# A change to a kernel

A Trainium2 kernel in raw Bass. Each change is traced through the code before it is run; then its result is given, and at the end why.

## The inputs

From the reference program:

~~~python
D_MODEL = 1024
BATCH = 1
SEQ = 512
DEPTH = 1
DEC_BATCH = 1
DEC_SEQ = 64
PAST_LEN = 512
CHUNK = 64
SSM_WIDTH = D_MODEL
SSM_GROUP = 16
SSM_GROUPS = SSM_WIDTH // SSM_GROUP
SSM_STATE = 64
N_HEADS = 16
HEAD_DIM = 64
N_KV_HEADS = 4
Q_PER_KV = N_HEADS // N_KV_HEADS
ATT_WIDTH = N_HEADS * HEAD_DIM
KV_WIDTH = N_KV_HEADS * HEAD_DIM
WINDOW = 128
WIN_CHUNKS = WINDOW // CHUNK
N_MEM = 256
X_HEADS = 4
X_HEAD_DIM = D_MODEL // X_HEADS
X_WIDTH = X_HEADS * X_HEAD_DIM
D_FF = 4 * D_MODEL
EPS = 1e-6
NEG_INF = -1e30
OFF_Q = SSM_WIDTH
OFF_K = OFF_Q + ATT_WIDTH
OFF_V = OFF_K + KV_WIDTH
OFF_GS = OFF_V + KV_WIDTH
OFF_GA = OFF_GS + D_MODEL
IN_WIDTH = OFF_GA + D_MODEL
kernel_name = "hybrid_s5_swa_streaming_step"
~~~

The reference program's inputs, by name, type and shape:

~~~text
x_prompt: float32 [1, 512, 1024]
x_sample: float32 [1, 64, 1024]
mem_prompt: float32 [1, 256, 1024]
cache_win_k: float32 [1, 1, 128, 4, 64]
cache_win_v: float32 [1, 1, 128, 4, 64]
state_ssm_re: float32 [1, 1, 64, 64]
state_ssm_im: float32 [1, 1, 64, 64]
cache_mem_k: float32 [1, 1, 256, 4, 256]
cache_mem_v: float32 [1, 1, 256, 4, 256]
norm_mix_pre: float32 [1, 1024]
norm_mix_post: float32 [1, 1024]
w_in: float32 [1, 1024, 4608]
ssm_a_re: float32 [1, 64, 64]
ssm_a_im: float32 [1, 64, 64]
ssm_log_dt: float32 [1, 64]
ssm_b_re: float32 [1, 64, 64, 16]
ssm_b_im: float32 [1, 64, 64, 16]
ssm_c_re: float32 [1, 64, 16, 64]
ssm_c_im: float32 [1, 64, 16, 64]
ssm_d: float32 [1, 1024]
w_glu: float32 [1, 1024, 1024]
attn_sinks: float32 [1, 16]
p_ssm: float32 [1, 1024, 1024]
p_att: float32 [1, 1024, 1024]
w_out: float32 [1, 1024, 1024]
norm_x_pre: float32 [1, 1024]
norm_x_post: float32 [1, 1024]
norm_mem: float32 [1, 1024]
w_xq: float32 [1, 1024, 1024]
w_xk: float32 [1, 1024, 1024]
w_xv: float32 [1, 1024, 1024]
w_xo: float32 [1, 1024, 1024]
norm_ff_pre: float32 [1, 1024]
norm_ff_post: float32 [1, 1024]
w_ff1: float32 [1, 1024, 4096]
w_ff2: float32 [1, 4096, 1024]
~~~

## The kernel

This version passes the check below. Parts that the changes do not touch are left out, as marked.

~~~python
import math
from contextlib import ExitStack
import concourse.bass as bass
from concourse import mybir
F32 = mybir.dt.float32
F32R = mybir.dt.float32r
I32 = mybir.dt.int32
ACT = mybir.ActivationFunctionType
ALU = mybir.AluOpType
AX = mybir.AxisListType
P = 128
D = 1024
KT = D // P
TP, TS = 512, 64
TT = TP + TS
# ... lines 16 to 20 left out
KV = NKV * HD
PAIRS = 32
SB = 4
NB = TT // SB
NBP = TP // SB
PB = 4
MAGIC = 1.5 * 2.0 ** 23
TWO_PI = 2 * math.pi
C1 = 6.28125
C2 = 0.0019350051879882812
C3 = TWO_PI - C1 - C2
T_Z, T_PATT, T_GLU, T_PSSM, T_WOUT = 0, 36, 44, 52, 60
T_XK, T_XV, T_XQ, T_XO, T_FF = 68, 76, 84, 92, 100
# ... lines 34 to 41 stand in the diff
class Chain:
    def __init__(self, eng, sem):
        self.eng, self.sem, self.base, self.k, self.i, self.per = eng, sem, 0, 0, None, 0
# ... lines 45 to 48 left out
    def enter(self, i, first, per):
        self.base += self.k - first * per
        self.k, self.i, self.per, self.first = 0, i, per, first
    def leave(self, end):
        assert self.k == self.per, (self.k, self.per)
        self.base += end * self.per
        self.k, self.i = 0, None
def build(nc, a):
    ds = bass.ds
    ctx = ExitStack()
    with ctx:
# ... lines 60 to 70 left out
        ident = at(0, "ident", [P, P])
        ones = at(512, "ones", [P, P])
        gains = at(1024, "gains", [P, 64])
        eps = at(1280, "eps", [P, 1])
        halfpi = at(1312, "halfpi", [P, 1])
        sink = at(1344, "sink", [P, 8])
        cidx = at(1376, "cidx", [P, NB])
        cmask = at(1952, "cmask", [P, NB])
        fin = at(2528, "fin", [P, 2, PAIRS, 2])
        init = at(3040, "init", [P, 2, PAIRS])
# ... lines 81 to 96 left out
        sq = at(N0, "sq", [P, 2, TT])
        raw = at(N0 + 2 * TT * 4, "raw", [P, 2, TT])
# ... lines 99 to 110 left out
        def nxt(name, shape, dt=F32):
            n = 4
            for s in shape[1:]:
                n *= s
            r = at(off[0], name, shape, dt)
            off[0] += (n + 31) // 32 * 32
            return r
# ... lines 118 to 139 stand in the diff
        npwi = at(N0 + 4 * TT * 4 + 1024, "npwi", [P, 5, PAIRS])
        thl = at(N0 + 4 * TT * 4 + 1664, "thl", [P, 3, PAIRS])
        earg = raw
# ... lines 143 to 146 left out
        vp = nxt("vp", [P, 9, KV])
        bias = nxt("bias", [P, 8, 192])
# ... lines 149 to 156 left out
        kout = nxt("kout", [P, 2, KV])
        fout = nxt("fout", [PAIRS, 4, P])
# ... lines 159 to 162 left out
        bH = at(S0, "bH", [P, KT, TT], F32R)
        bL = at(S0 + KT * TT * 4, "bL", [P, KT, TT], F32R)
# ... lines 165 to 183 left out
        gp = ctx.enter_context(nc.psum_tensor("gp", [P, 4, 512], F32))
        sp_ = ctx.enter_context(nc.psum_tensor("sp", [P, 4, 512], F32))
        x_copy = nc.dram_tensor("x_scratch", (P, KT * TT), F32).ap()
# ... lines 187 to 192 stand in the diff
        x_spilled = sem("x_spilled")
        x_back = sem("x_back")
        v_read = sem("v_read")
# ... lines 196 to 208 left out
        state_stored = sem("state_stored")
# ... lines 210 to 213 left out
        evac_act = sem("evac_act")
        evac_dve = sem("evac_dve")
        in_h = sem("in_h")
        in_l = sem("in_l")
        raw_ready = sem("raw_ready")
# ... lines 219 to 247 left out
        tab_ps = sem("tab_ps")
        xtab_cp = sem("xtab_cp")
        toep_cp = sem("toep_cp")
# ... lines 251 to 257 stand in the diff
        y_evac = sem("y_evac")
        gelu_done = sem("gelu_done")
        fin_ps = sem("fin_ps")
        fin_cp = sem("fin_cp")
        va_ps = sem("va_ps")
        va_cp = sem("va_cp")
# ... lines 264 to 320 left out
        def _(sp):
# ... lines 322 to 325 left out
            for i, (t0, n) in enumerate(tok):
                src = a["x_prompt"][0, t0:t0 + n, :] if i < 4 else a["x_sample"][0]
# ... lines 328 to 333 left out
            for i, name in enumerate(("ssm_a_re", "ssm_a_im", None, "state_ssm_re", "state_ssm_im")):
                if name:
                    src = a[name][0] if len(a[name].shape) == 3 else a[name][0, 0]
# ... lines 337 to 353 left out
            for t0, name in ((T_PATT, "p_att"), (T_GLU, "w_glu"), (T_PSSM, "p_ssm"), (T_WOUT, "w_out"), (T_XK, "w_xk"),
                             (T_XV, "w_xv"), (T_XQ, "w_xq"), (T_XO, "w_xo")):
                for j in range(8):
                    load_w(t0 + j, j % 2, w_of[name][:, :, j * P:(j + 1) * P])
                    if t0 == T_PATT and j >= 3:
                        load_gate = j - 3
                        if load_gate == 0:
# ... lines 361 to 363 left out
                            sp.wait_ge(y_ps, 8)
# ... lines 365 to 390 left out
            for h in range(2):
# ... lines 392 to 394 left out
                sp.dma_start(a["y_sample"][0][:, c], yst[0:TS, 4, c]).then_inc(stored, 16)
            sp.wait_ge(stored, 16 * 6)
            sp.wait_ge(state_stored, 16 * 8)
            sp.wait_ge(mem_stored, 16 * 2)
        @block.gpsimd
        def _(pool):
# ... lines 401 to 405 left out
            seq(g.tensor_scalar(cmask[:], cidx[:], 1.0, 0.0, ALU.min, ALU.add))
            seq(g.memset(ident[:], 0.0))
            g.affine_select(out=ident[:], in_=ident[:], compare_op=ALU.not_equal, fill=1.0, base=0,
# ... lines 409 to 415 stand in the diff
            def phase_args(m):
                sh = [P, PB, NB]
                th = bk(thl[:, 0, ds(PB * m, PB)], sh)
                tl = bk(thl[:, 1, ds(PB * m, PB)], sh)
                ci = cidx[:].unsqueeze(1).broadcast_to(sh)
                e0 = earg[:, 0].rearrange("p (j c) -> p j c", j=PB)
                e1 = earg[:, 1].rearrange("p (j c) -> p j c", j=PB)
# ... lines 423 to 427 left out
                g.tensor_tensor(e0, e0, e1, ALU.add).then_inc(earg_ready, 1)
            def in_table(m):
                pool.wait_ge(tab_ps, m)
                sh = [P, PB, SB, 16]
                for c, (f0, f1, op) in enumerate(((0, 1, ALU.subtract), (1, 0, ALU.add))):
                    for i, (f, b) in enumerate(((f0, 0), (f1, 1))):
                        fa = fb[:, f, :, ds(PB * m, PB)].rearrange("p s j -> p j s").unsqueeze(3).broadcast_to(sh)
                        ba = btab[:, b, :, ds(PB * m, PB)].rearrange("p k j -> p j k").unsqueeze(2).broadcast_to(sh)
                        last = g.tensor_tensor(prod[:, i, :, 0:SB, :], fa, ba, ALU.mult)
# ... lines 437 to 448 stand in the diff
                    for i, (f, b) in enumerate((f0, f1)):
                        fa = f[:, :, ds(PB * m, PB)].rearrange("p s j -> p j s").unsqueeze(3).broadcast_to(sh)
                        ca = ctab[:, b, ds(PB * m, PB), :].unsqueeze(2).broadcast_to(sh)
                        last = g.tensor_tensor(prod[:, i], fa, ca, ALU.mult)
# ... lines 453 to 458 left out
                last.then_inc(tab_ready, 1)
                pool.wait_ge(tab_ready, m + 1)
# ... lines 461 to 476 stand in the diff
            pool.wait_ge(in_h, KT)
            phase_args(0)
            for m in range(PAIRS // PB):
# ... lines 480 to 487 stand in the diff
                    phase_args(m + 1)
            pool.wait_ge(gemm_done, T_PATT)
            for j in range(2):
                r = slice(64 * j, 64 * j + 64)
# ... lines 492 to 494 left out
            for half in range(2):
                there = slice(64 - 64 * half, 128 - 64 * half)
                g.tensor_copy(kx[64 * half:64 * half + 64], z[there, 16:18, :]).then_inc(kx_ready, 1)
                pool.wait_ge(kx_ready, half + 1)
            pool.wait_ge(va_cp, 6)
            for half in range(2):
                there = slice(64 - 64 * half, 128 - 64 * half)
                g.tensor_copy(ksx[64 * half:64 * half + 64], ks[there]).then_inc(kx_ready, 1)
                pool.wait_ge(kx_ready, half + 3)
            def sum_squares(n):
                for k in range(1, KT):
                    pool.wait_ge(sq_ready, SQUARES[n] + k + 1)
                    g.tensor_tensor(acc[:], acc[:], sq[:, k % 2], ALU.add).then_inc(sq_used, 1)
# ... lines 508 to 511 left out
            for k in range(KT):
                pool.wait_ge(x_part, k + 1)
                g.tensor_tensor(x[:, k, :], x[:, k, :], raw[:, k % 2, :], ALU.add).then_inc(x_done, 1)
# ... lines 515 to 518 left out
        def _(act):
            seq = Chain(act, act_seq)
            s_ = nc.scalar
            def split_h(t, j):
                w, s = j % 2, j % 4
                act.wait_ge(w_loaded[w], 8 * (t - w) + 16)
                if not isinstance(t, int) or t >= 4:
                    act.wait_ge(gemm_done, t - 3)
                s_.activation(wH[s][:], wraw[w][:], ACT.Copy).then_inc(wh_done, 1)
            def result(j):
                return gp[:, 2 * (j % 2):2 * (j % 2) + 2, 0:HT]
# ... lines 530 to 540 left out
            def row_h(i):
                t0, n = tok[i]
# ... lines 543 to 546 left out
                last.then_inc(xh_done, 1) if i < 4 else last.then_inc(in_h, KT)
# ... lines 548 to 550 left out
            s_.activation(gains[:], sp_[:, 3, 0:64], ACT.Copy).then_inc(g_cp, 1)
# ... lines 552 to 559 left out
            def square(n, src, k):
                if k == 0:
                    if n > 1:
                        act.wait_ge(sum_ps, n - 1)
                    s_.activation(acc[:], src, ACT.Square).then_inc(sq_ready, 1)
                else:
                    if k > 2:
                        act.wait_ge(sq_used, ADDS[n] + k - 2)
                    s_.activation(sq[:, k % 2], src, ACT.Square).then_inc(sq_ready, 1)
            def square_for_pe(src, k):
                if k >= 2:
                    act.wait_ge(x4_used, k - 1)
                s_.activation(sq[:, k % 2], src, ACT.Square).then_inc(sq_ready, 1)
# ... lines 573 to 576 left out
            def keep_rstd(n, i):
                act.wait_ge(rstd_ps, n)
                s_.activation(halves(rs[:]), sp_[:, 0:2, 0:HT], ACT.Copy).then_inc(rs_ready, 1)
            def cut_x(gain, k):
                s_.activation(aH[:, k, :], x[:, k, :], ACT.Copy, scale=gains[:, 8 * gain + k:8 * gain + k + 1]).then_inc(in_h, 1)
            n_raw = [0]
            def cut_h(dst, src):
                n_raw[0] += 1
                act.wait_ge(raw_ready, n_raw[0])
                s_.activation(dst, src, ACT.Copy).then_inc(in_h, 1)
            def evac_z(t, j):
                act.wait_ge(gemm_done, t + 1)
                if 8 <= t < 16:
                    q = q4[:, (t - 8) // 2, :, (t % 2) * CH:(t % 2 + 1) * CH]
# ... lines 591 to 596 stand in the diff
                split_h(t + AHEAD, t + AHEAD)
                if t == 0:
                    act.wait_ge(st_ps, 1)
                    s_.activation(dz[:, 0:5, :], sp_[:, 3, 0:160].rearrange("p (i r) -> p i r", i=5), ACT.Copy).then_inc(st_cp, 1)
                if t == 1:
                    act.wait_ge(st_ps, 2)
                    for c in range(2):
                        for q in range(2):
                            src = sp_[0:64, 2 * c + q, :].rearrange("p (r g k) -> p g r k", g=2, k=16)
# ... lines 606 to 610 left out
                if t == 2:
                    act.wait_ge(st_ps, 3)
                    s_.activation(btab[:].rearrange("p c k r -> p c (k r)"), sp_[:, 0:2, :], ACT.Copy).then_inc(st_cp, 1)
# ... lines 614 to 617 left out
                    s_.activation(dz[:, 12], dz[:, 9], ACT.Sin, scale=-0.5, bias=halfpi[:, 0:1]).then_inc(disc_a, 1)
                evac_z(t, t)
                for i in {3: (0, 1), 4: (2, 3), 5: (4,)}.get(t, ()):
                    t0, n = tok[i]
                    for kh in range(2):
                        act.wait_ge(xt_ps, 2 * i + kh + 1)
                        src = sp_[:, (2 * i + kh) % 4, :].rearrange("p (k c) -> p k c", k=4)[:, :, 0:n]
# ... lines 625 to 646 stand in the diff
                    act.wait_ge(gate_stored[j % 2], 8 * (n - j % 2))
# ... lines 648 to 668 stand in the diff
            with nc.allow_non_contiguous_dma(reason="16 sinks, once"):
                for j in range(2):
                    for par in range(2):
                        src = a["attn_sinks"][0].rearrange("(r j p) -> j p r", j=2, p=2)[j, par]
                        act.dma_start(sink[64 * j:64 * j + 64, 4 * par:4 * par + 4],
                                      src.partition_broadcast(64)).then_inc(sink_loaded, 16)
            for i in range(5):
                act.wait_ge(va_ps, i + 1)
                n = 2 if i < 4 else 1
                rows_ = P if i < 4 else TS
                s_.activation(vp[0:rows_, 2 * i:2 * i + n, :],
                              gp[0:rows_, i % 4, 0:n * KV].rearrange("p (i c) -> p i c", i=n), ACT.Copy).then_inc(va_cp, 1)
            act.wait_ge(va_ps, 6)
            s_.activation(kout[:, 0, :], gp[:, 1, 0:KV], ACT.Copy)
# ... lines 683 to 698 stand in the diff
                    last = s_.activation(sc[b][:, i, c0:192], sc[b][:, i, c0:192], ACT.Exp, bias=negm[:, b, i:i + 1],
                                         accum_out=den[:, b, i:i + 1])
# ... lines 701 to 707 left out
            def band_step(n, b, wide=True, before=True, c0=0):
                for h in range(2):
                    if wide:
                        act.wait_ge(pt_ps, 2 * n + h + 1)
                        s_.activation(pta[b][:, 4 * h:4 * h + 4, :],
                                      sp_[:, 0, :].rearrange("p (i c) -> p i c", i=4), ACT.Copy).then_inc(pta_cp, 1)
                    if h == 0 and before:
                        turned(n - 1)
# ... lines 716 to 721 stand in the diff
                for b in range(2):
                    band_step(2 * i + b, b)
# ... lines 724 to 728 left out
            act.wait_ge(state_stored, 16 * 8)
            for k in range(KT):
                s_.activation(aH[:, k, :].rearrange("p (n q) -> p n q", q=CH), att_slab(k), ACT.Copy).then_inc(in_h, 1)
# ... lines 732 to 736 left out
            for j in range(8):
                split_h(T_PATT + j + AHEAD, j + AHEAD)
                if j == 0:
                    gate_sig(0)
                    act.wait_ge(y_evac, 9)
# ... lines 742 to 748 stand in the diff
                split_h(T_GLU + j + AHEAD, j + AHEAD)
                act.wait_ge(gemm_done, T_GLU + j + 1)
                s_.activation(halves(raw[:, j % 2]), result(j), ACT.Sigmoid).then_inc(evac_act, 1)
                cut_h(aH[:, j, :], sq[:, j % 2])
# ... lines 753 to 772 left out
            for j in range(8):
# ... lines 774 to 776 left out
                s_.activation(halves(o[:, j, :]), result(j), ACT.Copy).then_inc(evac_act, 1)
                act.wait_ge(evac_act, ACT_BEFORE[T_WOUT] + j + 1)
# ... lines 779 to 784 left out
            def evac_mem(t, j):
# ... lines 786 to 788 left out
                dst = mkT[:, j, :] if t < T_XV else mvT[:, j % 2, :]
                s_.activation(dst, gp[:, 2 * (j % 2), 0:NMEM], ACT.Copy).then_inc(evac_act, 1)
# ... lines 791 to 802 left out
            for i in range(4):
                act.wait_ge(smk_ps, i + 1)
                s_.activation(smkT[:, 2 * i:2 * i + 2, :],
                              sp_[:, 2 + i % 2, :].rearrange("p (k c) -> p k c", k=2), ACT.Copy).then_inc(smk_cp, 1)
# ... lines 807 to 821 left out
            def cross_out(i):
                t0, n = tok[i]
# ... lines 824 to 878 left out
        def _(dve):
            seq = Chain(dve, dve_seq)
            v = nc.vector
            def split_l(t, j):
                w, s = j % 2, j % 4
                dve.wait_ge(wh_done, t + 1)
                v.tensor_tensor(wL[s][:], wraw[w][:], wH[s][:], ALU.subtract).then_inc(wl_done, 1)
            def result(j):
                return gp[:, 2 * (j % 2):2 * (j % 2) + 2, 0:HT]
# ... lines 888 to 890 left out
            def cut_l(dst, src, h):
                n_in[0] += 1
                dve.wait_ge(in_h, n_in[0])
                v.tensor_tensor(dst, src, h, ALU.subtract).then_inc(in_l, 1)
# ... lines 895 to 904 left out
            def row_l(i):
                t0, n = tok[i]
# ... lines 907 to 967 left out
            for t in range(8):
# ... lines 969 to 1010 left out
                if t == 4:
# ... lines 1012 to 1032 left out
                    tt(d(21), pw[:, 0, 4, :], init[:, 1], ALU.mult)
                    tt(d(22), pw[:, 1, 4, :], init[:, 0], ALU.mult)
                    v.tensor_tensor(a4init[:, 1], d(21), d(22), ALU.add).then_inc(coef_ready, 1)
                    dve.wait_ge(st_ps, 3)
# ... lines 1037 to 1061 stand in the diff
                for i, c in ((0, 0), (2, 1)):
# ... lines 1063 to 1122 stand in the diff
                for j in range(2):
                    head = 4 * (i % 4) + 2 * j + i // 4
                    r = slice(64 * j, 64 * j + 64)
                    last = v.tensor_scalar(bias[r, i, :], dist[r, :], -2.0 ** (-8.0 * (head + 1) / 16), None, ALU.mult)
# ... lines 1127 to 1173 left out
            band_step(8, 0, ahead=False)
            dve.wait_ge(state_stored, 16 * 8)
            for k in range(KT):
# ... lines 1177 to 1183 stand in the diff
            for j in range(8):
# ... lines 1185 to 1191 stand in the diff
                dve.wait_ge(gsig_ready, 8 + j + 1)
                dve.wait_ge(gemm_done, T_PSSM + j + 1)
                v.tensor_tensor(halves(sq[:, j % 2]), result(j), halves(gsig[:, j % 2]), ALU.mult).then_inc(evac_dve, 1)
                dve.wait_ge(evac_dve, 8 + j + 1)
                dve.wait_ge(in_l, n_in[0])
                v.tensor_tensor(raw[:, j % 2], sq[:, j % 2], m1[:, j, :], ALU.add).then_inc(raw_ready, 1)
# ... lines 1198 to 1216 left out
            def kv_out(i):
                dve.wait_ge(kvt_ps, i + 1)
                dst = mk if i < 8 else mv
# ... lines 1220 to 1235 left out
            for j in range(8):
# ... lines 1237 to 1239 left out
                v.tensor_tensor(halves(xq[:, j, :]), result(j), halves(rs[:]), ALU.mult).then_inc(evac_dve, 1)
            def cross_max(i):
# ... lines 1242 to 1247 left out
                ps = gp[0:n, 2 * (i % 2):2 * (i % 2) + 2, :].rearrange("p b (h c) -> p b h c", h=2)
# ... lines 1249 to 1260 left out
            for i in range(5):
# ... lines 1262 to 1265 left out
                t0, n = tok[i]
# ... lines 1267 to 1305 left out
        def _(pe):
            mm = nc.tensor.matmul
            tr = nc.tensor.transpose
# ... lines 1309 to 1352 left out
            def z_slab(t, j, ready=None):
                free = None if isinstance(t, int) and t < 2 else (evac_act, t - 1)
                gemm(t, j, aH, aL, free, ready, ((0, 256), (256, 320)) if isinstance(t, int) and 8 <= t < 16 else ((0, HT), (HT, HT)))
            for t in range(8):
# ... lines 1357 to 1377 left out
                for i in {3: (0, 1), 4: (2, 3), 5: (4,)}.get(t, ()):
# ... lines 1379 to 1381 left out
                    for kh in range(2):
                        if i >= 2:
                            pe.wait_ge(xt_cp, 2 * i + kh - 3)
                        for k in range(4):
# ... lines 1386 to 1433 stand in the diff
                    pe.wait_ge(s_read, n)
                for kv in range(4):
                    for par in range(2):
                        r = slice(64 * par, 64 * par + 64)
# ... lines 1438 to 1441 left out
            def k_keys(n, c0):
                c = slice(CH * n - 2 * CH + c0, CH * n + CH)
# ... lines 1444 to 1462 stand in the diff
                    pe.wait_ge(va_cp, i // 2 - 3)
                n = P if i < 8 else TS
                for h in range(2):
                    last = tr(gp[0:n, (i // 2) % 4, (i % 2) * KV + h * P:(i % 2) * KV + (h + 1) * P],
                              z[:, 18 + h, CH * i:CH * i + n], ident[:])
                if i % 2 or i == 8:
                    last.then_inc(va_ps, 1)
            pe.wait_ge(cache_loaded, 32)
            pe.wait_ge(va_cp, 3)
            for h in range(2):
                tr(gp[:, 1, h * P:(h + 1) * P], z[:, 16 + h, TP - P:TP], ident[:])
                tr(gp[0:TS, 1, KV + h * P:KV + (h + 1) * P], z[:, 16 + h, TP:TT], ident[:])
                last = tr(gp[:, 2, h * P:(h + 1) * P], ck[:, h * P:(h + 1) * P], ident[:])
# ... lines 1476 to 1486 stand in the diff
                    pe.wait_ge(att_done, n)
                else:
                    pe.wait_ge(va_cp, 7)
# ... lines 1490 to 1492 left out
            def band_step(n, b, wide, narrow, v_wide, v_narrow, scores):
# ... lines 1494 to 1517 left out
                if narrow:
                    pe.wait_ge(ptb_cp, 2 if isinstance(n, int) and n == 0 else 2 * n)
# ... lines 1520 to 1528 left out
            def v_pair(n):
                return lambda c: vp[:, ds(n, 1), c].rearrange("p o c -> p (o c)")
            def v_one(n):
# ... lines 1532 to 1537 stand in the diff
                band_step(n, n % 2, True, True, v_pair(n - 2), v_one(n),
                          lambda: band_scores(n + 2, n % 2, 0, k_keys(n + 2, 0)))
# ... lines 1540 to 1564 left out
            def kv_turn(i):
                pe.wait_ge(evac_act, ACT_BEFORE[T_XK] + i + 1)
                if i >= 2:
                    pe.wait_ge(kvt_cp, i - 1)
                src = mkT[:, i, :] if i < 8 else mvT[:, i % 2, :]
# ... lines 1570 to 1596 left out
            def cross_scores(i):
                t0, n = tok[i]
# ... lines 1599 to 1693 left out
            for k in range(KT):
# ... lines 1695 to 1697 left out
                for i, (t0, n) in enumerate(tok):
                    dst = gp[0:n, 2 * (k % 2) + i // 4, (i % 4) * P:(i % 4 + 1) * P]
# ... lines 1700 to 1726 left out
~~~

## The check

Each version is built for the chip and then run in the instruction-level simulator with its race detector on. The run must end, and the outputs must be finite and agree with the reference within bounds. A version can fail by a data race, a semaphore race, a deadlock, NaN or inf, wrong values, a read of memory that it has not written, or a refusal by the build. The simulator fills memory that was never written with NaN and refuses most reads of bytes that still belong to an earlier tile.

## Change 1, to the kernel above

~~~diff
--- before.py
+++ after.py
@@ -34,8 +34,7 @@
 QUARTERS = 4
 T_END = T_FF + 16 * QUARTERS
 AHEAD = 3
-SSM_SLABS = {m: list(range(12 + 4 * m, 16 + 4 * m)) for m in range(-1, 5)}
-SSM_SLABS[5], SSM_SLABS[6] = [32, 33], [34, 35]
+SSM_SLABS = {m: list(range(12 + 3 * m, 15 + 3 * m)) for m in range(8)}
 G_MIX_PRE, G_MIX_POST, G_X_PRE, G_X_POST, G_MEM, G_FF_PRE, G_FF_POST, G_D = range(8)
 VEC_ROWS = ("norm_mix_pre", "norm_mix_post", "norm_x_pre", "norm_x_post", "norm_mem", "norm_ff_pre", "norm_ff_post",
             "ssm_d")
@@ -118,22 +117,23 @@
         btab = nxt("btab", [P, 2, 16, PAIRS])
         ctab = nxt("ctab", [P, 2, PAIRS, 16])
         pw = nxt("pw", [P, 2, 5, PAIRS])
-        xm = nxt("xm", [P, 2, PB, SB, 32])
+        xm = nxt("xm", [P, 2, SB, PB, 32])
         zm = [nxt("zm0", [P, 2, PB, SB + 1, 32])]
         dz = at(off[0], "dz", [P, 32, PAIRS])
-        xt = nxt("xt", [P, 2, PB, P])
-        toep = [nxt("toep0", [P, PB, P])]
+        xt = nxt("xt", [P, 2, SB, P])
+        toep = [nxt("toep0", [P, P])]
         rho = [nxt("rho0", [P, PB, NB])]
         prod = nxt("prod", [P, 2, PB, SB + 1, 16])
         braw = at(off[0], "braw", [PAIRS, 2, P, 16])
         rot = nxt("rot", [P, 4, PB, NB])
         hs = nxt("hs", [P, 2, PB, NB + 1])
-        ub, er, ei = ([nxt(f"{n}0", [P, PB, NB])] for n in ("ub", "er", "ei"))
+        er, ei = ([nxt(f"{n}0", [P, PB, NB])] for n in ("er", "ei"))
         assert off[0] <= S0 + 52700, off[0] - S0
         off[0] = X0
         zm.append(nxt("zm1", [P, 2, PB, SB + 1, 32]))
-        toep.append(nxt("toep1", [P, PB, P]))
-        for n, l in (("rho", rho), ("ub", ub), ("er", er), ("ei", ei)):
+        zm.append(nxt("zm2", [P, 2, PB, SB + 1, 32]))
+        toep.append(nxt("toep1", [P, P]))
+        for n, l in (("rho", rho), ("er", er), ("ei", ei)):
             l.append(nxt(f"{n}1", [P, PB, NB]))
         assert off[0] <= A0
         fb = at(N0 + 4 * TT * 4, "fb", [P, 2, SB, PAIRS])
@@ -187,6 +187,11 @@
         gates = nc.dram_tensor("gates_scratch", (16, P, TT), F32).ap()
         def att_slab(k):
             return q4[:, k // 2, :, (k % 2) * CH:(k % 2 + 1) * CH]
+        Y0, T0 = 2 * NB, 3 * NB
+        v_slot = [sp_[:, :, c * NB:(c + 1) * NB] for c in range(2)]
+        y_slot = sp_[:, :, Y0:Y0 + NB]
+        def by_time(ap):
+            return ap.rearrange("p (s c) -> p c s", s=SB)
         def sem(name):
             return ctx.enter_context(nc.semaphore(name))
         x_loaded = [sem(f"x_loaded{i}") for i in range(5)]
@@ -251,7 +256,6 @@
         earg_ready = sem("earg_ready")
         trig_ready = sem("trig_ready")
         e_ready = sem("e_ready")
-        u_built = sem("u_built")
         v_ps = sem("v_ps")
         h_ready = sem("h_ready")
         y_ps = sem("y_ps")
@@ -409,7 +413,6 @@
                             pattern=[[-1, P]], channel_multiplier=1).then_inc(const_ready, 1)
             g.memset(xm[:], 0.0)
             g.memset(zm[0][:], 0.0)
-            g.memset(toep[0][:], 0.0)
             seq(g.memset(fin[:], 0.0))
             def bk(ap, shape):
                 return ap.unsqueeze(len(ap.shape)).broadcast_to(shape)
@@ -437,12 +440,12 @@
                     seq(last)
                     for h in range(2):
                         r = slice(64 * h, 64 * h + 64)
-                        seq(g.tensor_tensor(xm[r, c, :, :, 16 * h:16 * h + 16], prod[r, 0, :, 0:SB, :],
+                        seq(g.tensor_tensor(xm[r, c, :, :, 16 * h:16 * h + 16].rearrange("p s j k -> p j s k"), prod[r, 0, :, 0:SB, :],
                                             prod[r, 1, :, 0:SB, :], op))
             def out_table(m):
-                if m >= 2:
-                    pool.wait_ge(y_ps, m - 1)
-                zb = zm[m % 2]
+                if m >= 3:
+                    pool.wait_ge(y_ps, m - 2)
+                zb = zm[m % 3]
                 sh = [P, PB, SB + 1, 16]
                 sets = (((pw[:, 0], 0), (pw[:, 1], 1), ALU.subtract), ((npwi[:], 0), (pw[:, 0], 1), ALU.subtract))
                 for c, (f0, f1, op) in enumerate(sets):
@@ -461,16 +464,10 @@
             def e_table(m):
                 if m >= 2:
                     pool.wait_ge(h_ready, m - 1)
-                eim, erm = ei[m % 2], er[m % 2]
                 pool.wait_ge(trig_ready, m + 1)
                 e0 = earg[:, 0].rearrange("p (j c) -> p j c", j=PB)
                 e1 = earg[:, 1].rearrange("p (j c) -> p j c", j=PB)
-                g.tensor_tensor(eim[:], e0, e1, ALU.mult)
-                seq(g.tensor_tensor(erm[:], e0, e0, ALU.mult))
-                g.tensor_scalar(eim[:], eim[:], 2.0, 0.0, ALU.mult, ALU.add)
-                g.tensor_scalar(erm[:], erm[:], -2.0, 1.0, ALU.mult, ALU.add)
-                g.tensor_tensor(rho[m % 2][:], bk(thl[:, 2, ds(PB * m, PB)], [P, PB, NB]),
-                                cmask[:].unsqueeze(1).broadcast_to([P, PB, NB]), ALU.mult).then_inc(e_ready, 1)
+                g.tensor_tensor(ei[m % 2][:], e0, e1, ALU.mult).then_inc(e_ready, 1)
                 pool.wait_ge(e_ready, m + 1)
             pool.wait_ge(coef_ready, 1)
             pool.wait_ge(st_cp, 3)
@@ -480,8 +477,8 @@
                 in_table(m)
                 if m == 1:
                     pool.wait_ge(x_spilled, 16)
-                    g.memset(toep[1][:], 0.0)
-                    seq(g.memset(zm[1][:], 0.0))
+                    g.memset(zm[1][:], 0.0)
+                    seq(g.memset(zm[2][:], 0.0))
                 out_table(m)
                 e_table(m)
                 if m < 7:
@@ -591,6 +588,9 @@
                     for h, (n0, n) in enumerate(((0, 4), (4, 5))):
                         last = s_.activation(q[:, n0:n0 + n], gp[:, 2 * (j % 2) + h, 0:n * CH].rearrange("p (n q) -> p n q", q=CH), ACT.Copy)
                     last.then_inc(evac_act, 1)
+                elif t < 8:
+                    s_.activation(z[:, t, :].rearrange("p (s h c) -> p h c s", s=SB, h=2),
+                                  result(j).rearrange("p h (c s) -> p h c s", s=SB), ACT.Copy).then_inc(evac_act, 1)
                 else:
                     s_.activation(halves(z[:, t, :]), result(j), ACT.Copy).then_inc(evac_act, 1)
             for t in range(8):
@@ -625,22 +625,21 @@
                         s_.activation(x[:, 4 * kh:4 * kh + 4, t0:t0 + n], src, ACT.Copy).then_inc(xt_cp, 1)
             def trig(m):
                 act.wait_ge(earg_ready, m + 1)
+                if m >= 2:
+                    act.wait_ge(h_ready, m - 1)
+                for j in range(PB):
+                    s_.activation(rho[m % 2][:, j, :], cmask[:], ACT.Copy, scale=thl[:, 2, PB * m + j:PB * m + j + 1])
                 seq(s_.activation(earg[:, 1], earg[:, 0], ACT.Abs))
+                s_.activation(er[m % 2][:].rearrange("p j c -> p (j c)"), earg[:, 1], ACT.Sin, scale=-TWO_PI, bias=halfpi[:, 0:1])
                 s_.activation(earg[:, 1], earg[:, 1], ACT.Sin, scale=-math.pi, bias=halfpi[:, 0:1])
                 s_.activation(earg[:, 0], earg[:, 0], ACT.Sin, scale=math.pi).then_inc(trig_ready, 1)
             trig(0)
-            def u_build(m, b):
-                if not isinstance(m, int) or m >= 1:
-                    act.wait_ge(v_ps, m)
-                act.wait_ge(evac_act, 8)
-                for j in range(PB):
-                    src = z[32 * j:32 * j + 32, ds(m, 1), :].rearrange("p o (c s) -> p (o s) c", s=SB)
-                    for s in range(SB):
-                        last = s_.activation(ub[b][32 * s:32 * s + 32, j, :], src[:, s], ACT.Copy)
-                last.then_inc(u_built, 1)
             def xt_copy(m):
                 act.wait_ge(tab_ps, m + 1)
-                s_.activation(xt[:].rearrange("p c j q -> p c (j q)"), sp_[:, 0:2, :], ACT.Copy).then_inc(xtab_cp, 1)
+                s_.activation(xt[:].rearrange("p c (a s) q -> p (c a) (s q)", a=2), sp_[:, :, 0:2 * P], ACT.Copy).then_inc(xtab_cp, 1)
+                if m >= 2:
+                    act.wait_ge(y_ps, m - 1)
+                s_.activation(toep[m % 2][:].rearrange("p (b c) -> p b c", b=2), sp_[:, 0:2, T0:T0 + 64], ACT.Copy).then_inc(toep_cp, 1)
             def evac_gate(t, j, n):
                 act.wait_ge(gemm_done, t + 1)
                 if not isinstance(n, int) or n >= 2:
@@ -648,21 +647,27 @@
                 s_.activation(halves(sq[:, j % 2]), result(j), ACT.Copy).then_inc(evac_act, 1)
                 act.wait_ge(evac_act, t + 1)
                 act.dma_start(gates[ds(n, 1)].rearrange("o p c -> p (o c)"), sq[:, j % 2]).then_inc(gate_stored[j % 2], 16)
-            def ssm_step(m, slabs, spill):
-                for i, t in enumerate(slabs):
+            def z_out(t):
+                if t < 20:
+                    evac_z(t, t)
+                else:
+                    evac_gate(t, t, t - 20)
+            def ssm_step(m):
+                for i, t in enumerate(SSM_SLABS[m]):
                     split_h(t + AHEAD, t + AHEAD)
-                    if i == 0:
-                        u_build(m + 1, (m + 1) % 2)
-                    if i == len(slabs) - 1 and m < 6:
-                        trig(m + 2)
-                    if spill:
-                        evac_gate(t, t, t - 20)
-                    else:
-                        evac_z(t, t)
-                    if i == len(slabs) // 2 - 1:
+                    z_out(t)
+                    if i == 1 and m < 7:
                         xt_copy(m + 1)
-            for m in range(-1, 7):
-                ssm_step(m, SSM_SLABS[m], m >= 2)
+                if m < 6:
+                    trig(m + 2)
+            for t in range(8, 12):
+                split_h(t + AHEAD, t + AHEAD)
+                z_out(t)
+                if t == 9:
+                    xt_copy(0)
+            trig(1)
+            for m in range(8):
+                ssm_step(m)
             act.wait_ge(tab_ps, 8)
             act.dma_start(cv[:], a["cache_win_v"][0, 0].rearrange("w h d -> w (h d)")).then_inc(cache_loaded, 16)
             act.dma_start(ck[:], a["cache_win_k"][0, 0].rearrange("w h d -> w (h d)")).then_inc(cache_loaded, 16)
@@ -683,16 +688,6 @@
             s_.activation(kout[0:TS, 1, :], gp[0:TS, 1, KV:2 * KV], ACT.Copy)
             s_.activation(ks[:, :, 0:128], gp[:, 2, 0:256].rearrange("p (h c) -> p h c", h=2), ACT.Copy)
             s_.activation(ks[:, :, 128:192], z[:, 16:18, TP:TT], ACT.Copy).then_inc(va_cp, 1)
-            act.wait_ge(va_ps, 7)
-            s_.activation(fout[:], sp_[0:PAIRS, 3, :].rearrange("p (i c) -> p i c", i=4), ACT.Copy).then_inc(va_cp, 1)
-            act.wait_ge(va_cp, 7)
-            flat = "w h d -> w (h d)"
-            act.dma_start(a["win_k_prompt"][0, 0].rearrange(flat), kout[:, 0, :]).then_inc(state_stored, 16)
-            act.dma_start(a["win_k_sample"][0, 0, 64:128].rearrange(flat), kout[0:TS, 1, :]).then_inc(state_stored, 16)
-            act.dma_start(a["win_v_prompt"][0, 0].rearrange(flat), vp[:, 6, :]).then_inc(state_stored, 16)
-            act.dma_start(a["win_v_sample"][0, 0, 64:128].rearrange(flat), vp[0:TS, 8, :]).then_inc(state_stored, 16)
-            for i, name in enumerate(("ssm_re_prompt", "ssm_im_prompt", "ssm_re_sample", "ssm_im_sample")):
-                act.dma_start(a[name][0, 0].rearrange("(r g) p -> r (g p)", g=2), fout[:, i, :]).then_inc(state_stored, 16)
             def soften(n, b, c0):
                 act.wait_ge(m_ready, n + 1)
                 for i in range(8):
@@ -716,6 +711,16 @@
                 if c0 is not None:
                     soften(n + 1, 1 - b, c0)
             soften(0, 0, 128)
+            act.wait_ge(va_ps, 7)
+            s_.activation(fout[:].rearrange("p (b i) c -> p b (i c)", b=2), sp_[0:PAIRS, 0:2, 0:2 * P], ACT.Copy).then_inc(va_cp, 1)
+            act.wait_ge(va_cp, 7)
+            flat = "w h d -> w (h d)"
+            act.dma_start(a["win_k_prompt"][0, 0].rearrange(flat), kout[:, 0, :]).then_inc(state_stored, 16)
+            act.dma_start(a["win_k_sample"][0, 0, 64:128].rearrange(flat), kout[0:TS, 1, :]).then_inc(state_stored, 16)
+            act.dma_start(a["win_v_prompt"][0, 0].rearrange(flat), vp[:, 6, :]).then_inc(state_stored, 16)
+            act.dma_start(a["win_v_sample"][0, 0, 64:128].rearrange(flat), vp[0:TS, 8, :]).then_inc(state_stored, 16)
+            for i, name in enumerate(("ssm_re_prompt", "ssm_im_prompt", "ssm_re_sample", "ssm_im_sample")):
+                act.dma_start(a[name][0, 0].rearrange("(r g) p -> r (g p)", g=2), fout[:, i, :]).then_inc(state_stored, 16)
             band_step(0, 0, wide=False, before=False, c0=64)
             band_step(1, 1)
             with act.Fori(1, 3) as i:
@@ -742,7 +747,7 @@
                     for k in range(KT):
                         s_.activation(z[:, k, :], z[:, k, :], ACT.Gelu_apprx_tanh).then_inc(gelu_done, 1)
                     act.wait_ge(gelu_done, 8)
-                s_.activation(bH[:, j, :], z[:, j, :], ACT.Copy).then_inc(in_h, 1)
+                s_.activation(bH[:, j, :].rearrange("p (c s) -> p c s", s=SB), by_time(z[:, j, :]), ACT.Copy).then_inc(in_h, 1)
                 if j:
                     gate_sig(j)
             for j in range(8):
@@ -1037,25 +1042,16 @@
                     v.memset(hs[:, :, :, 0:1], 0.0).then_inc(y_evac, 1)
             def b4(ap, m):
                 return ap[:, ds(PB * m, PB)].unsqueeze(2)
-            def toep_out(m, b):
-                dve.wait_ge(tab_ps, m + 1)
-                ps = sp_[0:32, 2, :].rearrange("p (j c) -> p j c", j=PB)
-                for s in range(SB):
-                    last = v.tensor_copy(toep[b][32 * s:32 * s + 32, :, 32 * s:P], ps[:, :, 0:P - 32 * s])
-                last.then_inc(toep_cp, 1)
-            def turn_in(m, b):
+            def turn_in(m):
                 dve.wait_ge(v_ps, m + 1)
                 dve.wait_ge(e_ready, m + 1)
-                sh = "p j c -> p (j c)"
-                vr = sp_[:, 0:2, 0:2 * NB]
-                vi = sp_[:, 2:4, 0:2 * NB]
-                e_r = er[b][:].rearrange(sh).rearrange("p (b c) -> p b c", b=2)
-                e_i = ei[b][:].rearrange(sh).rearrange("p (b c) -> p b c", b=2)
-                r = [rot[:, i].rearrange(sh).rearrange("p (b c) -> p b c", b=2) for i in range(4)]
+                vr, vi = v_slot
+                e_r, e_i = er[m % 2][:], ei[m % 2][:]
+                r = [rot[:, i] for i in range(4)]
                 v.tensor_tensor(r[0], vr, e_r, ALU.mult)
-                v.tensor_tensor(r[1], vi, e_i, ALU.mult)
+                v.scalar_tensor_tensor(r[1], vi, 2.0, e_i, ALU.mult, ALU.mult)
                 v.tensor_tensor(r[2], vi, e_r, ALU.mult)
-                v.tensor_tensor(r[3], vr, e_i, ALU.mult).then_inc(v_read, 1)
+                v.scalar_tensor_tensor(r[3], vr, 2.0, e_i, ALU.mult, ALU.mult).then_inc(v_read, 1)
                 dve.wait_ge(v_read, m + 1)
                 v.tensor_tensor(r[0], r[0], r[1], ALU.add)
                 seq(v.tensor_tensor(r[2], r[2], r[3], ALU.subtract))
@@ -1063,60 +1059,39 @@
                     w = rot[:, i, :, NBP:NBP + 1]
                     last = v.tensor_tensor(w, w, b4(a4init[:, c], m), ALU.add)
                 seq(last)
-            def scan_and_turn(m, b):
+            def scan_and_turn(m):
+                b = m % 2
                 sh = "p j c -> p (j c)"
                 v.tensor_tensor_scan(rot[:, 1].rearrange(sh), rho[b][:].rearrange(sh), rot[:, 0].rearrange(sh), 0.0,
                                      ALU.mult, ALU.add)
                 seq(v.tensor_tensor_scan(rot[:, 3].rearrange(sh), rho[b][:].rearrange(sh), rot[:, 2].rearrange(sh), 0.0,
                                          ALU.mult, ALU.add))
                 v.tensor_tensor(rot[:, 0], rot[:, 1], er[b][:], ALU.mult)
-                seq(v.tensor_tensor(rot[:, 2], rot[:, 3], ei[b][:], ALU.mult))
+                seq(v.scalar_tensor_tensor(rot[:, 2], rot[:, 3], 2.0, ei[b][:], ALU.mult, ALU.mult))
+                if m:
+                    y_out(m - 1)
                 v.tensor_tensor(hs[:, 0, :, 1:NB + 1], rot[:, 0], rot[:, 2], ALU.subtract)
-                v.tensor_tensor(rot[:, 1], rot[:, 1], ei[b][:], ALU.mult)
+                v.scalar_tensor_tensor(rot[:, 1], rot[:, 1], 2.0, ei[b][:], ALU.mult, ALU.mult)
                 seq(v.tensor_tensor(rot[:, 3], rot[:, 3], er[b][:], ALU.mult))
                 seq(v.tensor_tensor(hs[:, 1, :, 1:NB + 1], rot[:, 1], rot[:, 3], ALU.add))
-                v.tensor_copy(fin[:, :, ds(PB * m, PB), 0:1], hs[:, :, :, NBP:NBP + 1])
-                seq(v.tensor_copy(fin[:, :, ds(PB * m, PB), 1:2], hs[:, :, :, NB:NB + 1]))
-                v.tensor_copy(hs[:, :, :, NBP:NBP + 1], init[:, :, ds(PB * m, PB)].unsqueeze(3)).then_inc(h_ready, 1)
+                v.tensor_copy(fin[:, :, PB * m:PB * m + PB, 0:1], hs[:, :, :, NBP:NBP + 1])
+                seq(v.tensor_copy(fin[:, :, PB * m:PB * m + PB, 1:2], hs[:, :, :, NB:NB + 1]))
+                v.tensor_copy(hs[:, :, :, NBP:NBP + 1], init[:, :, PB * m:PB * m + PB].unsqueeze(3)).then_inc(h_ready, 1)
             def y_out(m):
                 dve.wait_ge(y_ps, m + 1)
-                for j in range(PB):
-                    r = slice(32 * j, 32 * j + 32)
-                    zu = z[r, ds(m, 1), :].rearrange("p o (c s) -> p (o s) c", s=SB)
-                    for s in range(SB):
-                        last = v.scalar_tensor_tensor(zu[:, s], zu[:, s], gains[r, ds(8 * G_D + m, 1)],
-                                                      sp_[32 * s:32 * s + 32, j // 2, (j % 2) * NB:(j % 2 + 1) * NB],
-                                                      ALU.mult, ALU.add)
-                last.then_inc(y_evac, 1)
-            def ssm_step(m, b, slabs):
-                short = len(slabs) == 2
-                for j in range(4):
-                    if not short:
-                        split_l(slabs[j] + AHEAD, j + AHEAD)
-                    elif j >= 2:
-                        split_l(slabs[j - 2] + AHEAD, slabs[j - 2] + AHEAD)
-                    if j == 0:
-                        turn_in(m, b)
-                    if j == 1:
-                        scan_and_turn(m, b)
-                    if j == 2:
-                        toep_out(m + 1, 1 - b)
-                    if j == 3:
-                        y_out(m)
+                u = z[:, m, :].rearrange("p (s c) -> p s c", s=SB)
+                v.scalar_tensor_tensor(u, u, gains[:, 8 * G_D + m:8 * G_D + m + 1], y_slot, ALU.mult, ALU.add).then_inc(y_evac, 1)
+            def ssm_step(m):
+                t0 = SSM_SLABS[m][0] + AHEAD
+                turn_in(m)
+                split_l(t0, t0)
+                scan_and_turn(m)
+                split_l(t0 + 1, t0 + 1)
+                split_l(t0 + 2, t0 + 2)
             for t in range(8, 12):
                 split_l(t + AHEAD, t + AHEAD)
-                if t == 10:
-                    toep_out(0, 0)
-            with dve.Fori(0, 2) as i:
-                seq.enter(i, 0, 2 * 7)
-                for b in range(2):
-                    m = 2 * i + b
-                    ssm_step(m, b, [12 + 4 * m + j for j in range(4)])
-            seq.leave(2)
-            for m in range(4, 7):
-                ssm_step(m, m % 2, SSM_SLABS[m])
-            turn_in(7, 1)
-            scan_and_turn(7, 1)
+            for m in range(8):
+                ssm_step(m)
             dve.wait_ge(dist_ready, 1)
             seq(v.scalar_tensor_tensor(dist[:], dist[:], -1.0, dist[:], ALU.mult, ALU.max))
             for i in range(8):
@@ -1177,7 +1152,8 @@
                 cut_l(aL[:, k, :].rearrange("p (n q) -> p n q", q=CH), att_slab(k), aH[:, k, :].rearrange("p (n q) -> p n q", q=CH))
             for j in range(8):
                 split_l(T_PATT + j + AHEAD, j + AHEAD)
-                cut_l(bL[:, j, :], z[:, j, :], bH[:, j, :])
+                natural = "p (c s) -> p c s"
+                cut_l(bL[:, j, :].rearrange(natural, s=SB), by_time(z[:, j, :]), bH[:, j, :].rearrange(natural, s=SB))
                 dve.wait_ge(gsig_ready, j + 1)
                 dve.wait_ge(gemm_done, T_PATT + j + 1)
                 v.tensor_tensor(halves(m1[:, j, :]), result(j), halves(gsig[:, j % 2]), ALU.mult).then_inc(evac_dve, 1)
@@ -1185,7 +1161,8 @@
                 split_l(T_GLU + j + AHEAD, j + AHEAD)
                 dve.wait_ge(evac_act, ACT_BEFORE[T_GLU] + j + 1)
                 dve.wait_ge(in_l, n_in[0])
-                v.tensor_tensor(sq[:, j % 2], raw[:, j % 2], z[:, j, :], ALU.mult).then_inc(raw_ready, 1)
+                v.tensor_tensor(sq[:, j % 2].rearrange(natural, s=SB), raw[:, j % 2].rearrange(natural, s=SB), by_time(z[:, j, :]),
+                                ALU.mult).then_inc(raw_ready, 1)
                 cut_l(aL[:, j, :], sq[:, j % 2], aH[:, j, :])
             for j in range(8):
                 split_l(T_PSSM + j + AHEAD, j + AHEAD)
@@ -1386,48 +1363,61 @@
                             c = (4 * kh + k) * P
                             last = tr(sp_[:, (2 * i + kh) % 4, k * P:k * P + n], xin[0:n, i, c:c + P], ident[0:n, 0:n])
                         last.then_inc(xt_ps, 1)
-            def table(m, b, first=False):
+            def table(m):
                 pe.wait_ge(tab_ready, m + 1)
-                if first:
+                if m == 0:
                     pe.wait_ge(xt_cp, 10)
                 else:
                     pe.wait_ge(v_read, m)
+                    pe.wait_ge(toep_cp, m)
+                    pe.wait_ge(y_evac, m)
                 for c in range(2):
-                    for j in range(PB):
-                        tr(sp_[:, c, j * P:(j + 1) * P], xm[:, c, j].rearrange("p s k -> p (s k)"), ident[:])
-                for j in range(PB):
+                    for q in range(SB):
+                        i = SB * c + q
+                        tr(sp_[:, i // 2, (i % 2) * P:(i % 2 + 1) * P], xm[:, c, q].rearrange("p j k -> p (j k)"), ident[:])
+                for h in range(2):
                     for c in range(2):
-                        last = mm(sp_[0:32, 2, j * P:(j + 1) * P], xm[:, c, j, SB - 1, :],
-                                  zm[b][:, c, j, 0:SB, :].rearrange("p s k -> p (s k)"), start=(c == 0), stop=(c == 1))
+                        for j in range(PB):
+                            last = mm(sp_[32 * j:32 * j + 32, h, T0:T0 + 64], xm[:, c, SB - 1, j, :],
+                                      zm[m % 3][:, c, j, 2 * h:2 * h + 2, :].rearrange("p s k -> p (s k)"),
+                                      start=(c == 0), stop=(c == 1), tile_position=(0, 32 * j))
                 last.then_inc(tab_ps, 1)
-            def inputs(m, b):
+            def inputs(m):
                 pe.wait_ge(xtab_cp, m + 1)
                 pe.wait_ge(toep_cp, m + 1)
-                pe.wait_ge(u_built, m + 1)
-                for c in (1, 0):
-                    if c == 0:
-                        pe.wait_ge(y_evac, m + 1)
-                    for j in range(PB):
-                        last = mm(sp_[:, 2 * c + j // 2, (j % 2) * NB:(j % 2 + 1) * NB], xt[:, c, j, :], ub[b][:, j, :],
-                                  start=True, stop=True)
+                pe.wait_ge(evac_act, 8)
+                for c in range(2):
+                    for q in range(SB):
+                        for j in range(PB):
+                            r = slice(32 * j, 32 * j + 32)
+                            last = mm(sp_[:, j, c * NB:(c + 1) * NB], xt[r, c, q, :], z[r, m, q * NB:(q + 1) * NB],
+                                      start=(q == 0), stop=(q == SB - 1), tile_position=(32 * j, 0))
                 last.then_inc(v_ps, 1)
-            def outputs(m, b, last_one=False):
+            def outputs(m):
                 pe.wait_ge(h_ready, m + 1)
-                if not last_one:
-                    pe.wait_ge(xtab_cp, m + 2)
-                for j in range(PB):
-                    dst = sp_[:, j // 2, (j % 2) * NB:(j % 2 + 1) * NB]
+                if m < 7:
+                    pe.wait_ge(v_read, m + 2)
+                pe.wait_ge(y_evac, m + 1)
+                def y(q, j):
+                    return sp_[32 * j:32 * j + 32, q, Y0:Y0 + NB]
+                for q in range(SB):
                     for c in range(2):
-                        mm(dst, zm[b][:, c, j, 1:SB + 1, :].rearrange("p s k -> p (s k)"), hs[:, c, j, 0:NB],
-                           start=(c == 0), stop=False)
-                    last = mm(dst, toep[b][:, j, :], ub[b][:, j, :], start=False, stop=True)
+                        for j in range(PB):
+                            mm(y(q, j), zm[m % 3][:, c, j, q + 1, :], hs[:, c, j, 0:NB], start=(c == 0), stop=False,
+                               tile_position=(0, 32 * j))
+                for q in range(SB):
+                    for n in range(q + 1):
+                        for j in range(PB):
+                            r = slice(32 * j, 32 * j + 32)
+                            last = mm(y(q, j), toep[m % 2][r, 32 * n:32 * n + 32], z[r, m, (q - n) * NB:(q - n + 1) * NB],
+                                      start=False, stop=(n == q), tile_position=(32 * j, 32 * j))
                 last.then_inc(y_ps, 1)
             z_slab(8, 0)
             z_slab(9, 1)
-            table(0, 0, first=True)
+            table(0)
             z_slab(10, 2)
             z_slab(11, 3)
-            inputs(0, 0)
+            inputs(0)
             def band_scores(n, b, c0, keys):
                 pe.wait_ge(kx_ready, 4 if n == 8 else 2)
                 if n >= 1:
@@ -1444,19 +1434,19 @@
                 return lambda kv, par: (z[:, 16 + kv // 2, c] if kv % 2 == par else kx[:, kv // 2, c])
             def sample_keys(kv, par):
                 return (ks if kv % 2 == par else ksx)[:, kv // 2, :]
-            def ssm_step(m, b, slabs):
-                half = len(slabs) // 2
-                j0 = slabs[0] if isinstance(slabs[0], int) else 0
-                for j in range(half):
-                    z_slab(slabs[j], j0 + j)
-                table(m + 1, 1 - b)
-                z_slab(slabs[half], j0 + half)
-                outputs(m, b)
-                if half == 2:
-                    z_slab(slabs[3], 3)
-                inputs(m + 1, 1 - b)
-            for m in range(7):
-                ssm_step(m, m % 2, SSM_SLABS[m])
+            def ssm_step(m):
+                a, b, c = SSM_SLABS[m]
+                z_slab(a, a)
+                if m:
+                    outputs(m - 1)
+                z_slab(b, b)
+                if m < 7:
+                    table(m + 1)
+                z_slab(c, c)
+                if m < 7:
+                    inputs(m + 1)
+            for m in range(8):
+                ssm_step(m)
             pe.wait_ge(evac_act, T_PATT)
             for i in range(9):
                 if i % 2 == 0 and i >= 8:
@@ -1476,11 +1466,7 @@
             last.then_inc(va_ps, 1)
             pe.wait_ge(va_cp, 6)
             band_scores(0, 0, 128, k_keys(0, 128))
-            outputs(7, 1, last_one=True)
-            for w in range(2):
-                for c in range(2):
-                    last = tr(sp_[0:PAIRS, 3, (2 * w + c) * P:(2 * w + c + 1) * P], fin[:, c, :, w], ident[:])
-            last.then_inc(va_ps, 1)
+            outputs(7)
             def turn_out(n, b):
                 pe.wait_ge(o_cp, n + 1)
                 if not isinstance(n, int) or n >= 1:
@@ -1532,6 +1518,11 @@
                 return lambda c: vp[0:64, ds(n, 1), c].rearrange("p o c -> p (o c)")
             band_scores(1, 1, 64, k_keys(1, 64))
             pe.wait_ge(y_evac, 9)
+            for w in range(2):
+                for c in range(2):
+                    last = tr(sp_[0:PAIRS, w, c * P:(c + 1) * P], fin[:, c, :, w], ident[:])
+            last.then_inc(va_ps, 1)
+            pe.wait_ge(va_cp, 7)
             band_step(0, 0, False, True, None, v_one(0), lambda: band_scores(2, 0, 0, k_keys(2, 0)))
             band_step(1, 1, True, False, v_pair(0), None, lambda: band_scores(3, 1, 0, k_keys(3, 0)))
             for n in range(2, 6):
~~~

### Trace

1. The hunks, in order.
- `SSM_SLABS`: three slabs per step, m=0..7, t=12..35.
- SBUF: `xm` and `xt` reordered, `toep` shrinks to [P,P], `ub` goes, `zm2` is added in the X0 area.
- `Y0=288`, `T0=432`; `v_slot` and `y_slot` span all four banks of `sp_`.
- `u_built` removed; the `toep` memsets removed.
- Pool: `xm` write rearranged; `zm[m%3]` waits `y_ps>=m-2`; `e_table` keeps only `ei`; memsets of `zm[1]`, `zm[2]`.
- ACT: slabs t<8 stored as (s,h,c); `trig` writes `rho` and `er`; `xt_copy` reads four banks and copies `toep`; new step order; the `fout` copy and state stores move after `soften(0,0,128)`; `by_time` reads.
- DVE: `toep_out` removed, factor 2 folded in, `y_out(m-1)` inside the scan, loop unrolled.
- PE: tiled `table`, `inputs`, `outputs`; new step order; `fin` transposes moved to banks 0 and 1.

2. Columns per bank: V 0:288, Y 288:432, T 432:496 (banks 0, 1), transposes 0:256. All lie under 512. SBUF: the S0 area loses `ub0` (2304 B) and 1536 B of `toep`. The X0 area gains `zm2` (5120 B) and loses 3840 B, a growth of 1280 B. `X0` and `A0` are left out, so the total cannot be formed.

3. Counts. `y_evac` starts at 1 from the `hs` memset, and `y_out(m)` brings it to m+2. PE order: table(0), inputs(0), then per step outputs(m-1), table(m+1), inputs(m+1). DVE order: turn_in(m), scan(m) containing y_out(m-1).

4. Do two engines meet in a bank of `sp_`? The Trainium skill, "PSUM — Partial Sum Buffer", says different columns of one bank and quadrant still collide.
- table(m) waits `v_read>=m`, `toep_cp>=m`, `y_evac>=m`. These cover turn_in(m-1), xt_copy(m-1) and y_out(m-2). For m=1: 1, 1, 1. For m=7: 7, 7, 7, so y_out(5) is done; outputs(6) comes later on PE.
- xt_copy(m) waits `tab_ps>=m+1`. The DVE reads already finished before table(m). The next PE write is inputs(m), behind `xtab_cp` and `toep_cp >= m+1`.
- turn_in(m) waits `v_ps>=m+1`. The next PE write, outputs(m-1), waits `v_read>=m+1`.
- y_out(m) waits `y_ps>=m+1`. The next PE write, table(m+2), waits `y_evac>=m+2`.
- outputs(7) waits `y_evac>=8`, which is y_out(6).
The banks pass between engines one at a time.

5. Deadlock in the loop? outputs(m-1) needs turn_in(m) and `h_ready>=m`; neither needs y_ps of that step. scan(m) needs y_ps≥m at y_out(m-1), and PE issues outputs(m-1) after z_slab(a). That slab's `split_l` was issued in step m-1. table(m+1) follows z_slab(b), also split earlier. DVE's `split_l(t0+1)` serves slab b of step m+1. On ACT, trig(m+2) waits `h_ready>=m+1` at the end of step m; scan(m) needs only work that ACT issued earlier. `split_h(c+3)` needs gemm(c-1)=b done, before table. Pool's out_table(m) needs outputs(m-3), in_table(m) needs `tab_ps>=m`, and e_table(m) needs trig(m), issued in ACT's step m-2. No cycle at m=0, 3 or 7.

6. Accumulation bits. In inputs, each j has its own bank, and group c=0 ends before c=1 starts. Row tiles write separate banks. In table, j selects the quadrant, h the bank. In outputs each (q,j) is one bank and quadrant with a single `start`. The second-phase tiles (32j,32j) write distinct quadrants. One doubt stays: y(q,j) is written first by a tile at (0,32j) with 128 rows, then by a 32-row tile at (32j,32j). "TensorE: Matmul & The Clock Gate" states that matmuls start and end in program order, but it also lets different row groups overlap. The first second-phase matmul hits bank 0, while the last first-phase ones hit bank 3. The skill's warning concerns row tiles of one tiling mode; whether this change of mode needs a wait, the Trainium skill does not say.

7. SBUF reuse.
- `toep[m%2]` is written whole, 2×64 columns, so no memset is needed; `y_ps>=m-1` frees it. Block n lies at 32n, as outputs reads it.
- `xt` overwrite: xt_copy(m+1) follows table(m+1), which follows turn_in(m), hence inputs(m).
- `zm[m%3]`: the previous reader is outputs(m-3), giving `y_ps=m-2`. `zm[2]` is zeroed at m=1, before out_table(2).
- `hs`: scan(m) writes it after y_out(m-1)'s wait for outputs(m-1).
- `rho`, `er`: freed by `h_ready>=m-1`; readers wait `e_ready`, which follows `trig_ready` on ACT's last instruction.
- `earg[:,1]`: `er` reads it after `seq(Abs)`, and the next ACT instruction overwrites it in place. That write-after-read sits on one in-order queue; whether the detector wants a wait there cannot be read from the printed lines.
- `z[:,m]`: y_out(m) writes after `y_ps>=m+1`, which follows both PE readers.

8. Values. `er`=sin(π/2−2π|x|)=cos 2πx, equal to the old 1−2sin²(πx). If |x|≤0.5 the argument stays within ±π/2; the range reduction is left out. `ei` lost its factor 2, and all four uses regain it. Token order: token = (h·72+c)·4+s with HT=288; destination index s·144+h·72+c; `by_time` inverts it. `xt` group (c,a), columns (s,q): bank 2c+a holds slabs q=2a+s, matching `i//2`, `i%2`. y(q) uses `zm` index q+1 and Toeplitz block n against input q−n, as before.

9. The tail. The last `y_out(7)` on DVE is in lines left out, so `y_evac>=9` is unchanged. band_scores(1) precedes the `fin` transposes on PE; ACT's soften(0) comes before `va_ps>=7`. Does either need `va_cp>=7`? turn_out does, later. band_scores(1) needs `s_read` from chunk 0, which does not depend on the `fout` copy in the printed lines. The transposes write banks 0 and 1 after `y_evac>=9`; `fin` is complete by `h_ready>=8`. `pe.wait_ge(va_cp, 7)` protects bank 1 before band_step. The banks that band_scores writes are left out: outputs(7) and y_out(7) now touch all four `sp_` banks, where earlier they touched 0 and 1. Scores in banks 2 or 3 would collide with y_out(7), since band_scores(1) is issued before the `y_evac` wait. That cannot be decided here.

10. One more reader: `inputs(0)` waits `evac_act>=8`, covering z slabs 0..7. table(0) now writes banks 2 and 3 too, behind `xt_cp>=10` and `tab_ready`, which follows `st_cp>=3`. `act.wait_ge(tab_ps, 8)` is met in step 6. The gate spill `sq` and `earg=raw` do not overlap.

11. Weighing. No printed line shows a certain fault. The possible ones are races: the unseen score banks against y_out(7), the mixed tile modes in outputs, and the unwaited overwrite of `earg[:,1]`. The riskiest new access in the loop is y_out's four-bank read, closed by `pe.wait_ge(y_evac, m)` in table. The version should pass, with a data race as the next likeliest outcome.

Verdict before the run: it passes the check (chance of passing: 62 in 100).

### Result

The version passed the check. It also gave the right result on a Trainium2 chip.

## Why change 1 passed

A near version failed with a data race:

~~~text
PsumBankConflict: PSUM bank conflict (core 0): DVE READ(sp) and the earlier PE WRITE(sp) both use PSUM bank 4, partitions 0-31, and nothing orders them: the earlier instruction is PE instruction #2920 and engine DVE is only synchronized with PE instructions through #2918.
Prior Instruction I-7215 :  PE Matmult out=[dt.float32@sp_set+128:[[2048, 32], [1, 128]]] in=[dt.float32@ident_set:[[128, 128], [1, 128]], dt.float32@fin_set+64:[[128, 128], [2, 32]]] start_tensor_calc=True stop_tensor_calc=True is_transpose=True tile_size=(128, 32) tile_position=(0, 0) 
[cut]
~~~

From that version to this one:

~~~diff
--- before.py
+++ after.py
@@ -689,14 +689,4 @@
             s_.activation(ks[:, :, 0:128], gp[:, 2, 0:256].rearrange("p (h c) -> p h c", h=2), ACT.Copy)
             s_.activation(ks[:, :, 128:192], z[:, 16:18, TP:TT], ACT.Copy).then_inc(va_cp, 1)
-            act.wait_ge(va_ps, 7)
-            s_.activation(fout[:].rearrange("p (b i) c -> p b (i c)", b=2), sp_[0:PAIRS, 0:2, 0:2 * P], ACT.Copy).then_inc(va_cp, 1)
-            act.wait_ge(va_cp, 7)
-            flat = "w h d -> w (h d)"
-            act.dma_start(a["win_k_prompt"][0, 0].rearrange(flat), kout[:, 0, :]).then_inc(state_stored, 16)
-            act.dma_start(a["win_k_sample"][0, 0, 64:128].rearrange(flat), kout[0:TS, 1, :]).then_inc(state_stored, 16)
-            act.dma_start(a["win_v_prompt"][0, 0].rearrange(flat), vp[:, 6, :]).then_inc(state_stored, 16)
-            act.dma_start(a["win_v_sample"][0, 0, 64:128].rearrange(flat), vp[0:TS, 8, :]).then_inc(state_stored, 16)
-            for i, name in enumerate(("ssm_re_prompt", "ssm_im_prompt", "ssm_re_sample", "ssm_im_sample")):
-                act.dma_start(a[name][0, 0].rearrange("(r g) p -> r (g p)", g=2), fout[:, i, :]).then_inc(state_stored, 16)
             def soften(n, b, c0):
                 act.wait_ge(m_ready, n + 1)
@@ -722,4 +712,14 @@
                     soften(n + 1, 1 - b, c0)
             soften(0, 0, 128)
+            act.wait_ge(va_ps, 7)
+            s_.activation(fout[:].rearrange("p (b i) c -> p b (i c)", b=2), sp_[0:PAIRS, 0:2, 0:2 * P], ACT.Copy).then_inc(va_cp, 1)
+            act.wait_ge(va_cp, 7)
+            flat = "w h d -> w (h d)"
+            act.dma_start(a["win_k_prompt"][0, 0].rearrange(flat), kout[:, 0, :]).then_inc(state_stored, 16)
+            act.dma_start(a["win_k_sample"][0, 0, 64:128].rearrange(flat), kout[0:TS, 1, :]).then_inc(state_stored, 16)
+            act.dma_start(a["win_v_prompt"][0, 0].rearrange(flat), vp[:, 6, :]).then_inc(state_stored, 16)
+            act.dma_start(a["win_v_sample"][0, 0, 64:128].rearrange(flat), vp[0:TS, 8, :]).then_inc(state_stored, 16)
+            for i, name in enumerate(("ssm_re_prompt", "ssm_im_prompt", "ssm_re_sample", "ssm_im_sample")):
+                act.dma_start(a[name][0, 0].rearrange("(r g) p -> r (g p)", g=2), fout[:, i, :]).then_inc(state_stored, 16)
             band_step(0, 0, wide=False, before=False, c0=64)
             band_step(1, 1)
@@ -1468,8 +1468,4 @@
             band_scores(0, 0, 128, k_keys(0, 128))
             outputs(7)
-            for w in range(2):
-                for c in range(2):
-                    last = tr(sp_[0:PAIRS, w, c * P:(c + 1) * P], fin[:, c, :, w], ident[:])
-            last.then_inc(va_ps, 1)
             def turn_out(n, b):
                 pe.wait_ge(o_cp, n + 1)
@@ -1523,4 +1519,9 @@
             band_scores(1, 1, 64, k_keys(1, 64))
             pe.wait_ge(y_evac, 9)
+            for w in range(2):
+                for c in range(2):
+                    last = tr(sp_[0:PAIRS, w, c * P:(c + 1) * P], fin[:, c, :, w], ident[:])
+            last.then_inc(va_ps, 1)
+            pe.wait_ge(va_cp, 7)
             band_step(0, 0, False, True, None, v_one(0), lambda: band_scores(2, 0, 0, k_keys(2, 0)))
             band_step(1, 1, True, False, v_pair(0), None, lambda: band_scores(3, 1, 0, k_keys(3, 0)))
~~~

The tightest place is the tail, where `y_out(7)` on DVE reads `y_slot = sp_[:, :, Y0:Y0 + NB]`, columns 288:432 of all four `sp_` banks, while PE still has to transpose `fin` into `sp_[0:PAIRS, w, ...]`, banks 0 and 1, partitions 0-31, columns 0:256. The columns are disjoint, but the Trainium skill, "PSUM — Partial Sum Buffer", states that two engines on one bank and quadrant collide whatever the columns.

The near version issued the transposes directly after `outputs(7)`. `y_ps` is incremented by the last matmul of `outputs(7)`, so DVE's `dve.wait_ge(y_ps, m + 1)` does not cover later PE writes. The message agrees: DVE is synchronized through #2918, and the unordered transpose of `fin` is #2920, at column 128, likely w=0, c=1. Its bank 4 is likely `sp_` bank 0, after the four banks of `gp`. The DVE read is likely `y_out(7)`; the message does not name it.

This version puts the transposes behind `pe.wait_ge(y_evac, 9)`: 1 from the `hs` memset plus 8 from `y_out`. `pe.wait_ge(va_cp, 7)` then holds `band_step` until ACT has copied `fout` out. ACT's copy moved after `soften(0, 0, 128)`. In the original kernel the transposes wrote bank 3 and `y_out` read banks 0 and 1.

The trace in hindsight. Step 9 held the deciding line: the `fin` transposes follow `y_evac>=9`, and `va_cp>=7` precedes `band_step`. Step 11 named `y_out`'s four-bank read as the riskiest new access in the loop, and held it closed by the wait in `table`. Step 10 overstates one point: the old `table` already wrote bank 2 on partitions 0-31 (`sp_[0:32, 2, ...]`), so only bank 3 and the other partitions of bank 2 are new. Step 9 rested on left-out lines: the `y_out(7)` call, the score banks, and band_scores(1)'s independence from the `fout` copy. Step 2's X0 total and step 8's argument range also lay in left-out lines. The pass settles, for the checker, the score banks against `y_out(7)`, the mixed tile modes in `outputs`, the overwrite of `earg[:, 1]` and the space. The correct chip run supports these without proving an order.

To carry over. When a change widens a PSUM read to more banks or moves a PE write to another bank, list every PE write issued after the instruction that carries the reader's semaphore. Each such write to the same bank and quadrant must be ordered with the reader, for instance by a wait on the reader's completion as here, even at disjoint columns.
